# A change to a kernel

A Trainium2 kernel in raw Bass. Each change is traced through the code before it is run; then its result is given, and at the end why.

## The inputs

From the reference program:

~~~python
D_MODEL = 1024
BATCH = 1
SEQ = 256
DEPTH = 2
N_MEM = 256
EPS = 1e-6
A_WIDTH = D_MODEL // 2
A_CONV = 3
B_HEADS = 8
B_HEAD_DIM = D_MODEL // (2 * B_HEADS)
DILATED_PATTERN = ((128, 1), (512, 4), (2048, 16))
C_HEADS = 8
C_HEAD_DIM = D_MODEL // C_HEADS
C_CONV = 4
C_CHUNK = 64
X_HEADS = 4
X_HEAD_DIM = 64
D_FF = 2816
N_EXPERTS = 8
TOP_K = 2
D_FF_EXPERT = D_FF // 2
N_EVEN = (DEPTH + 1) // 2
N_ODD = DEPTH // 2
N_META = 16
BLOCK = 128
D_INNER = 2 * D_MODEL
SSD_HEAD_DIM = 64
SSD_HEADS = D_INNER // SSD_HEAD_DIM
SSD_GROUPS = 8
SSD_HEADS_PER_GROUP = SSD_HEADS // SSD_GROUPS
SSD_STATE = 128
CONV_WIDTH = 4
CONV_DIM = D_INNER + 2 * SSD_GROUPS * SSD_STATE
ATTN_HEAD_DIM = 64
ATTN_Q_HEADS = D_MODEL // ATTN_HEAD_DIM
ATTN_KV_HEADS = ATTN_Q_HEADS // 4
ATTN_REP = ATTN_Q_HEADS // ATTN_KV_HEADS
D_ATTN = ATTN_Q_HEADS * ATTN_HEAD_DIM
D_KV = ATTN_KV_HEADS * ATTN_HEAD_DIM
WINDOW = 128
ROPE_THETA = 10000.0
N_BRANCH = 2
D_FF_2 = 4 * D_MODEL
def setup_inputs(seed=0):
    out = dict(first_inputs(seed))
    for name, value in second_inputs(seed + 1).items():
        if name != "x":
            out[name + "_2"] = value
    return out
def setup_inputs(seed=0):
    import zlib
    import numpy as np
    out = dict(_drawn_inputs(seed))
    spreads = {}
    factors = {'norm_xattn': 8.0,
     'ev_k_norm': 2.894,
     'xa_q_norm': 2.935,
     'norm1_g_2': 3.955,
     'b_gate_2': 8.0,
     'conv_b_2': 8.0,
     'd_skip_2': 64.0,
     'ssd_norm_g_2': 5.996,
     'q_norm_g_2': 8.0,
     'k_norm_g_2': 8.0,
     'sinks_2': 26.243,
     'norm2_g_2': 2.953}
    for name, (base, spread) in spreads.items():
        noise = np.random.default_rng([zlib.crc32(name.encode()), seed]).standard_normal(out[name].shape)
        drawn = base * np.exp(spread * noise) if base else spread * noise
        out[name] = jnp.asarray(drawn.astype(out[name].dtype))
    for name, factor in factors.items():
        out[name] = (out[name] * factor).astype(out[name].dtype)
    return out
~~~

## The kernel

This version passes the check below. Parts that the changes do not touch are left out, as marked.

~~~python
from contextlib import ExitStack
import numpy as np
import concourse.bass as bass
from concourse import mybir
F32 = mybir.dt.float32
F32R = mybir.dt.float32r
U32 = mybir.dt.uint32
ALU = mybir.AluOpType
ACT = mybir.ActivationFunctionType
AX_X = mybir.AxisListType.X
P = 128
D = 1024
# ... lines 13 to 24 left out
DELTA_LEVELS = 7
# ... lines 26 to 28 left out
SSD_HEADS, SSD_GROUPS, SSD_R, SSD_P = 32, 8, 4, 64
# ... lines 30 to 68 left out
def plan_stream():
    plan, order = {}, []
    for name, kind, size in STREAM:
# ... lines 72 to 93 left out
        plan[name] = segs
# ... lines 95 to 98 left out
    for seg in order:
# ... lines 100 to 102 left out
        seg.unit_base, seg.part_base, seg.slot_base = units_before, parts_before, slots_before
# ... lines 104 to 133 left out
    for seg, after in zip(order, order[1:] + [None]):
        seg.after = after
# ... lines 136 to 138 left out
    return plan, order, slots_before
def split_segment(seg, n):
    a = Segment(seg.name, n, seg.slots, seg.units, seg.unit0)
    b = Segment(seg.name, seg.iters - n, seg.slots, seg.units, 0)
    for s, done in ((a, 0), (b, n)):
# ... lines 144 to 147 left out
        s.unit_base = seg.unit_base + done * len(seg.units)
        s.part_base = seg.part_base + done * seg.parts
        s.slot_base = seg.slot_base + done * len(seg.slots)
    a.after, b.after = b, seg.after
# ... lines 152 to 167 left out
    at, out = 0, {}
# ... lines 169 to 174 left out
        self.sem, self.base = sem, 0
    def at(self, n):
        return self.base + n
# ... lines 178 to 181 left out
        self.sem, self.count = sem, 0
# ... lines 183 to 186 left out
class Program:
    def __init__(self, nc, ctx, block, upto):
        self.nc, self.ctx, self.block, self.upto = nc, ctx, block, upto
        self.counts = {}
        self.plan, self.order, self.n_slots = plan_stream()
        end = self.order[-1]
        if end.iters > 1:
            self.plan[end.name] = self.order[-1:] = list(split_segment(end, end.iters - 1))
            self.plan[end.name][1].unit0 = (end.iters - 1) * len(end.units)
# ... lines 196 to 200 left out
        self.unit_free = self.sem("unit_free")
# ... lines 202 to 224 left out
        self.ps = ctx.enter_context(nc.psum_tensor("ps", [P, 8, 512], F32))
    def sem(self, name):
        return self.ctx.enter_context(self.nc.semaphore(name))
    def counted(self, name):
        if name not in self.counts:
            self.counts[name] = Counted(self.sem(name))
        return self.counts[name]
    def par(self, name, first=0, n=1):
        at = self.par_at[name][0] + first
# ... lines 234 to 237 left out
        at, size = self.con_at[name]
# ... lines 239 to 256 left out
    def stage_end(self):
        self.stages += 1
        goal = 3 * self.stages
        for start in (self.block.tensor, self.block.scalar, self.block.vector):
            @start
            def _(eng):
                eng.drain().then_inc(self.stage_done, 1)
                eng.wait_ge(self.stage_done, goal)
# ... lines 265 to 270 left out
def at_dyn(view, first, n, size=None):
    return view[:, first:first + n] if isinstance(first, int) else view[:, bass.ds(first, n)]
# ... lines 273 to 296 left out
def gemm(p, name, xs, T, act_unit=None, dve_unit=None, signals=(), pair=lambda j: j % 2, before=None,
         act_late=None):
    for seg in p.plan[name]:
        nu = len(seg.units)
        @p.block.tensor
        def _(pe):
            def body(i):
                for j, unit in enumerate(seg.units):
                    number = seg.unit_base + j + 1
                    if number > 2:
                        pe.wait_ge(p.unit_free, i * nu + (number - 2))
                    used = sorted({c[0] for chunk in unit for c in chunk})
                    for s in used:
# ... lines 310 to 313 left out
                        for w, parts in ((p.w_high, (0, 1)), (p.w_low, (0,))):
                            if w is p.w_low and s in seg.first_used[j]:
                                pe.wait_ge(p.split, number)
                            for c, chunk in enumerate(unit):
                                for n, (slot, k, col, xk, which) in enumerate(chunk):
                                    if slot != s:
                                        continue
                                    for x in parts:
                                        if before is not None and w is p.w_high and x == 0:
                                            before(pe, i, j, n)
                                        mm = pe.matmul(p.ps[:, 2 * pair(j) + c, 0:T], w[:, b, col:col + P], xs[which][x][:, xk, 0:T],
# ... lines 325 to 328 left out
        for unit_fn, split_fn, start in ((act_unit, round_slot, p.block.scalar), (dve_unit, rest_slot, p.block.vector)):
            @start
            def _(eng):
                def body(i):
                    for j, unit in enumerate(seg.units):
# ... lines 334 to 340 left out
                        if unit_fn is not None:
                            eng.wait_ge(p.part_done, i * seg.parts + (seg.part_base + seg.part_end[j]))
                            unit_fn(eng, i, i * nu + (seg.unit0 + j), j, p.ps[:, 2 * pair(j):2 * pair(j) + len(unit), 0:T])
# ... lines 344 to 350 left out
    for name, n in signals:
        p.counted(name).close(n)
def take_copy(p, dst, T, per=2, func=ACT.Copy):
    def unit(act, i, u, j, bank):
        act.activation(at_dyn(dst, per * u, per)[:, :, 0:T], bank, func).then_inc(p.unit_free, 1)
    return unit
def take_add(p, dst, T, per):
    def unit(dve, i, u, j, bank):
        out = at_dyn(dst, per * u, per)[:, :, 0:T]
        dve.tensor_tensor(out, bank, out, ALU.add).then_inc(p.unit_free, 1)
    return unit
def split_activations(p, src, n, T, dst=None):
    high, low = dst or (p.high[:, 0:n, 0:T], p.low[:, 0:n, 0:T])
    done = p.counted("high_ready")
    @p.block.scalar
    def _(act):
        for k in range(0, n, 4):
            m = min(4, n - k)
            act.activation(high[:, k:k + m], src[:, k:k + m], ACT.Copy).then_inc(done.sem, 1)
    @p.block.vector
    def _(dve):
        for c, k in enumerate(range(0, n, 4)):
            m = min(4, n - k)
            dve.wait_ge(done.sem, done.at(c + 1))
            dve.tensor_tensor(low[:, k:k + m], src[:, k:k + m], high[:, k:k + m].bitcast(F32), ALU.subtract)
    done.close(-(-n // 4))
    p.stage_end()
    return [(high, low)]
def norm(p, src, gain, gain0, T):
    sq = p.u[:, :, 0:T]
    half = KD // 2
    squares, sums, means, roots = (p.counted(n) for n in ("squares_ready", "sums_ready", "means_ready", "roots_ready"))
    normed, high = p.counted("normed"), p.counted("high_ready")
    @p.block.scalar
    def _(act):
        act.activation(sq[:, 0:half], src[:, 0:half, 0:T], ACT.Square).then_inc(squares.sem, 1)
        act.wait_ge(means.sem, means.at(1))
        act.activation(p.rstd[:, 0:T], p.rstd[:, 0:T], ACT.Sqrt).then_inc(roots.sem, 1)
        for c in range(2):
            act.wait_ge(normed.sem, normed.at(c + 1))
            act.activation(p.high[:, c * half:(c + 1) * half, 0:T], p.u[:, c * half:(c + 1) * half, 0:T], ACT.Copy).then_inc(high.sem, 1)
    @p.block.tensor
    def _(pe):
        pe.wait_ge(squares.sem, squares.at(2))
        for k in range(KD):
            mm = pe.matmul(p.ps[:, 7, 0:T], p.con("ones"), sq[:, k], start=(k == 0), stop=(k == KD - 1))
        mm.then_inc(sums.sem, 1)
    @p.block.vector
    def _(dve):
        dve.tensor_tensor(sq[:, half:], src[:, half:KD, 0:T], src[:, half:KD, 0:T], ALU.mult).then_inc(squares.sem, 1)
        dve.wait_ge(sums.sem, sums.at(1))
        dve.tensor_scalar(p.rstd[:, 0:T], p.ps[:, 7, 0:T], 1.0 / D, EPS, ALU.mult, ALU.add).then_inc(means.sem, 1)
        dve.wait_ge(roots.sem, roots.at(1))
        p.dve_steps.link(dve, dve.reciprocal(p.rstd[:, 0:T], p.rstd[:, 0:T]))
        for k in range(KD):
            ins = dve.scalar_tensor_tensor(p.u[:, k, 0:T], src[:, k, 0:T], p.par(gain, gain0 + k), p.rstd[:, 0:T], ALU.mult, ALU.mult)
            if k % half == half - 1:
                ins.then_inc(normed.sem, 1)
        for c in range(2):
            dve.wait_ge(high.sem, high.at(c + 1))
            ks = slice(c * half, (c + 1) * half)
            dve.tensor_tensor(p.low[:, ks, 0:T], p.u[:, ks, 0:T], p.high[:, ks, 0:T].bitcast(F32), ALU.subtract)
    for s, n in ((squares, 2), (sums, 1), (means, 1), (roots, 1), (normed, 2), (high, 2)):
        s.close(n)
    p.stage_end()
    return [(p.high, p.low)]
def head_norm(p, x, gains, T, heads, scale, eps, group=1):
# ... lines 418 to 422 left out
    squares, sums, means, roots, inverse, spread, scaled = (p.counted(s) for s in (
# ... lines 424 to 427 left out
    def _(act):
        for b, (c, m) in enumerate(pieces):
            if b >= 2:
                act.wait_ge(sums.sem, sums.at(b - 1))
            act.activation(sq[:, 4 * (b % 2):4 * (b % 2) + m], x[:, c:c + m], ACT.Square).then_inc(squares.sem, 1)
        act.wait_ge(means.sem, means.at(1))
        act.activation(rstd, rstd, ACT.Sqrt).then_inc(roots.sem, 1)
# ... lines 435 to 452 left out
    def _(dve):
        dve.wait_ge(sums.sem, sums.at(len(pieces)))
        dve.tensor_scalar(rstd, p.ps[0:rows, 7, 0:T], scale, eps, ALU.mult, ALU.add).then_inc(means.sem, 1)
        if heads == 2:
            dve.tensor_copy(picks.rearrange("r (c m) -> r c m", m=P // 2), p.con("ident", n=rows, rows=rows)[:, :, None].to_broadcast([rows, rows, P // 2]))
        dve.wait_ge(roots.sem, roots.at(1))
        dve.reciprocal(rstd, rstd).then_inc(inverse.sem, 1)
        for g in range(ng):
            dve.wait_ge(spread.sem, spread.at(g + 1))
            for c in range(g * group, (g + 1) * group):
                ins = dve.scalar_tensor_tensor(x[:, c], x[:, c], gains[c], p.ps[:, g % 7, 0:T], ALU.mult, ALU.mult)
            ins.then_inc(scaled.sem, 1)
    for s, k in ((squares, len(pieces)), (sums, len(pieces)), (means, 1), (roots, 1), (inverse, 1), (spread, ng), (scaled, ng)):
        s.close(k)
    p.stage_end()
def to_tokens(p, src, n_chunks, tiles, dst, T):
    groups = [(i, o, n, c, min(4, n_chunks - c)) for i, (o, n) in enumerate(tiles) for c in range(0, n_chunks, 4)]
    turned, moved = p.counted("turned"), p.counted("moved")
    @p.block.tensor
    def _(pe):
        for g, (i, o, n, c0, m) in enumerate(groups):
            if g >= 4:
                pe.wait_ge(moved.sem, moved.at(g - 3))
            for c in range(m):
                mm = pe.transpose(p.ps[0:n, 4 + g % 4, c * P:(c + 1) * P], src[:, c0 + c, o:o + n], p.con("ident"))
            mm.then_inc(turned.sem, 1)
    @p.block.scalar
    def _(act):
        for g, (i, o, n, c0, m) in enumerate(groups):
            act.wait_ge(turned.sem, turned.at(g + 1))
            act.activation(dst[0:n, i, c0 * P:(c0 + m) * P], p.ps[0:n, 4 + g % 4, 0:m * P], ACT.Copy).then_inc(moved.sem, 1)
    turned.close(len(groups))
    moved.close(len(groups))
    p.stage_end()
def from_tokens(p, src, dst, tiles):
    groups = [(i, o, n, c) for i, (o, n) in enumerate(tiles) for c in (0, 4)]
    turned, moved = p.counted("turned"), p.counted("moved")
    @p.block.tensor
    def _(pe):
        pe.wait_ge(p.loaded, p.n_loads)
        for g, (i, o, n, c0) in enumerate(groups):
            if g >= 4:
                pe.wait_ge(moved.sem, moved.at(g - 3))
            for c in range(4):
                mm = pe.transpose(p.ps[:, 4 + g % 4, c * P:c * P + n], src[0:n, i, (c0 + c) * P:(c0 + c + 1) * P],
                                  p.con("ident", n=n, rows=n))
            mm.then_inc(turned.sem, 1)
    @p.block.scalar
    def _(act):
        for g, (i, o, n, c0) in enumerate(groups):
            act.wait_ge(turned.sem, turned.at(g + 1))
            bank = p.ps[:, 4 + g % 4, :].rearrange("p (c t) -> p c t", t=P)
            act.activation(dst[:, c0:c0 + 4, o:o + n], bank[:, :, 0:n], ACT.Copy).then_inc(moved.sem, 1)
    turned.close(len(groups))
    moved.close(len(groups))
    p.stage_end()
def attention(p, items, scale, at):
    masked, at = p.area(at, 3, L2)
    probs, at = p.area(at, 4, L2)
    turned_p, at = p.area(at, 3, 3, P)
    small, at = p.area(at, 4, 8)
    names = ("scores_ready", "masked_ready", "exp_ready", "probs_ready", "probs_turned", "turned_ready", "heads_ready", "heads_moved")
    scores, mask_ok, exp_ok, prob_ok, turn_ok, tcopy_ok, head_ok, moved = (p.counted(n) for n in names)
# ... lines 516 to 579 left out
    def _(act):
# ... lines 581 to 591 left out
        def do_copy(i):
# ... lines 593 to 596 left out
            bank = p.ps[:, 3 + i % 3, 0:3 * P].rearrange("p (n t) -> p n t", t=P)
# ... lines 598 to 604 left out
            for r, (n, m, rows) in enumerate(runs):
                ins = act.activation(turned_p[0:rows, i % 3, n:m, 0:t["nq"]], bank[0:rows, n:m, 0:t["nq"]], ACT.Copy)
# ... lines 607 to 621 left out
    p.stage_end()
# ... lines 623 to 634 left out
def layer_even(p):
    T = SEQ
    proj, at = p.area(p.a0, 24, T)
    padded, at = p.area(at, 4, T + A_CONV - 1)
    cat, at = p.area(at, 8, T)
    v_tok, at = p.area(at, 2, 512)
    x = norm(p, p.h, "norm_mix", 0, T)
    gemm(p, "ev_in", x, T, act_unit=take_copy(p, proj, T))
    p.stage_end()
    gb, gc, xc, q, k, v = (proj[:, 4 * i:4 * i + 4] for i in range(6))
    @p.block.vector
    def _(dve):
        dve.memset(padded[:, :, 0:A_CONV - 1], 0.0)
        p.dve_steps.link(dve, dve.tensor_tensor(padded[:, :, A_CONV - 1:], gc, xc, ALU.mult))
        for c in range(4):
            w = lambda j: p.par("ev_conv", j * 4 + c)
            p.dve_steps.link(dve, dve.tensor_scalar(cat[:, c], padded[:, c, 0:T], w(0), None, ALU.mult))
            for j in range(1, A_CONV):
                p.dve_steps.link(dve, dve.scalar_tensor_tensor(cat[:, c], padded[:, c, j:j + T], w(j), cat[:, c], ALU.mult, ALU.add))
        dve.tensor_tensor(cat[:, 0:4], cat[:, 0:4], gb, ALU.mult)
# ... lines 655 to 658 left out
    gemm(p, "ev_out", x, T, dve_unit=take_add(p, p.h, T, 2))
    p.stage_end()
def memory_heads(p, layer):
    T = SEQ
    kv, at = p.area(p.a0, 4, T)
    x = norm(p, p.mem, "norm_mem", KD * layer, T)
    gemm(p, f"xa_kv{layer}", x, T, act_unit=take_copy(p, kv, T))
    p.stage_end()
    k = p.mem_k[:, 2 * layer:2 * layer + 2]
    @p.block.scalar
    def _(act):
        p.act_steps.link(act, act.activation(k, kv[:, 0:2], ACT.Copy))
    head_norm(p, k, [p.par("xa_k_norm", layer)] * 2, T, 2, 1.0 / 64, EPS)
    to_tokens(p, kv[:, 2:4], 2, TILES1, p.mem_v[:, 2 * layer:2 * layer + 2], T)
def cross_attention(p, layer):
    T = SEQ
    q, at = p.area(p.a0, 2, T)
    o, at = p.area(at, 2, T)
    x = norm(p, p.h, "norm_xattn", KD * layer, T)
    gemm(p, f"xa_q{layer}", x, T, act_unit=take_copy(p, q, T))
    p.stage_end()
# ... lines 680 to 684 left out
    gemm(p, f"xa_o{layer}", x, T, dve_unit=take_add(p, p.h, T, 2))
    p.stage_end()
def gated_hidden(p, hidden, silu, prod, kt, weight=None):
    T = SEQ
    gated, product, high = p.counted("gate_ready"), p.counted("product_ready"), p.counted("high_ready")
    up = p.counted("up_ready")
    def act_unit(act, i, u, j, bank):
        if j >= kt:
            return
        act.activation(silu[:, j % 2], bank[:, 0], ACT.Silu).then_inc(gated.sem, 1)
        act.wait_ge(product.sem, u + product.at(1))
        act.activation(chunk(0, u, j), prod[:, j % 2], ACT.Copy).then_inc(high.sem, 1)
    def chunk(part, u, j):
        return (at_dyn(hidden[part], u, 1) if weight is None else hidden[part][:, j:j + 1])[:, 0]
    def dve_unit(dve, i, u, j, bank):
        top = bank[:, 1]
        if weight is not None:
            dve.tensor_tensor(prod[:, j % 2], top, at_dyn(weight, i, 1)[:, 0], ALU.mult).then_inc(up.sem, 1)
# ... lines 703 to 707 left out
        dve.tensor_tensor(chunk(1, u, j), prod[:, j % 2], chunk(0, u, j).bitcast(F32), ALU.subtract).then_inc(p.unit_free, 1)
    return act_unit, dve_unit
def dense_ffn(p):
    T, kt = SEQ, D_FF // P
    hidden, at = p.split_area(p.a0, kt, T)
    silu, at = p.area(at, 2, T)
    prod, at = p.area(at, 2, T)
    x = norm(p, p.h, "norm_ffn", 0, T)
    act_unit, dve_unit = gated_hidden(p, hidden, silu, prod, kt)
    gemm(p, "ff_gu", x, T, act_unit, dve_unit, [("gate_ready", kt), ("product_ready", kt), ("high_ready", kt)])
    p.stage_end()
    gemm(p, "ff_down", [hidden], T, dve_unit=take_add(p, p.h, T, 1))
    p.stage_end()
def conv_silu(p, name, dst, T, weights, w0, n_chunks, bias, b0, units, at):
    padded, at = p.area(at, 4, T + 3)
    acc, at = p.area(at, 4, T)
    step = p.counted("conv_step")
    unit_base = p.plan[name][0].unit_base
    @p.block.vector
    def _(dve):
        p.dve_steps.link(dve, dve.memset(padded[:, :, 0:3], 0.0))
    def act_unit(act, i, u, j, bank):
        b = 2 * (j % 2)
        act.activation(padded[:, b:b + 2, 3:3 + T], bank, ACT.Copy)
        for c in range(2):
            w = p.par_dyn(weights, 2 * u + (w0 + 3 * n_chunks + c))
            if bias is None:
                ins = act.activation(acc[:, b + c], bank[:, c], ACT.Copy, scale=w)
            else:
                ins = act.activation(acc[:, b + c], bank[:, c], ACT.Identity, scale=w, bias=p.par_dyn(bias, 2 * u + (b0 + c)))
        ins.then_inc(p.unit_free, 1)
    def act_late(act, u, j):
        b = 2 * (j % 2)
        act.wait_ge(step.sem, 6 * u + step.at(6))
        act.activation(at_dyn(dst, 2 * u, 2)[:, :, 0:T], acc[:, b:b + 2], ACT.Silu)
    def dve_unit(dve, i, u, j, bank):
        b = 2 * (j % 2)
        dve.wait_ge(p.unit_free, u + (unit_base + 1))
# ... lines 746 to 751 left out
    return dict(act_unit=act_unit, dve_unit=dve_unit, signals=[("conv_step", 6 * units)], act_late=act_late)
def layer_odd(p):
    T, H = SEQ, C_HEADS
    qkv, at = p.area(p.a0, 24, T)
    x = norm(p, p.h, "norm_mix", KD, T)
    rows, at = p.area(at, 8, T)
    top = at
    small_ok = p.counted("small_ready")
# ... lines 760 to 762 left out
    def _(pe):
        for s in range(2):
            for k in range(KD):
                mm = pe.matmul(p.ps[0:H, 6 + s, 0:T], p.par("od_small", 16 * k + 8 * s, 8), p.u[:, k, 0:T], start=(k == 0), stop=(k == KD - 1))
        mm.then_inc(small_ok.sem, 1)
# ... lines 768 to 770 left out
    def _(dve):
        p.dve_steps.link(dve, dve.tensor_scalar(t[0], t[1], na, -1.0, ALU.mult, ALU.mult))
        for c in range(2):
            s = slice(c * DELTA_CHUNK, (c + 1) * DELTA_CHUNK)
            dve.tensor_tensor_scan(gcum[:, s], t[0][:, s], t[0][:, s], 0.0, ALU.add, ALU.bypass)
    p.stage_end()
    conv = conv_silu(p, "od_in", qkv, T, "od_conv", 0, 24, None, 0, 12, top)
    segs = p.plan["od_in"]
    p.plan["od_qkv"], p.plan["od_gate"] = ([s] for s in split_segment(segs[0], 3))
    gemm(p, "od_qkv", x, T, **conv)
    p.stage_end()
    q, k, v = qkv[:, 0:8], qkv[:, 8:16], qkv[:, 16:24]
    head_norm(p, qkv[:, 0:16], [C_DIM ** -0.5] * 8 + [1.0] * 8, T, 1, 1.0, EPS)
    out, at = p.area(top, 8, T)
    state, at = p.area(at, 8, C_DIM)
    cols, at = p.area(at, 2, 5, H)
# ... lines 787 to 790 left out
    gate, _ = p.area(keep, 8, T)
    gemm(p, "od_gate", x, T, act_unit=take_copy(p, gate, T, func=ACT.Silu))
    p.stage_end()
    @p.block.vector
    def _(dve):
        dve.tensor_tensor(out, out, gate, ALU.mult)
    p.stage_end()
    x = split_activations(p, out, 8, T)
    gemm(p, "od_out", x, T, dve_unit=take_add(p, p.h, T, 2))
    p.stage_end()
def softplus_rows(p, bank, bias, a_log, t, na, also=None):
    ready, args, tables = p.counted("small_ready"), p.counted("softplus_arg_ready"), p.counted("softplus_table_ready")
    @p.block.vector
    def _(dve):
        link = p.dve_steps.link
        dve.wait_ge(ready.sem, ready.at(1))
        link(dve, dve.tensor_scalar(t[0], bank, bias, None, ALU.add))
        link(dve, dve.tensor_scalar(t[1], t[0], -1.0, None, ALU.mult))
        dve.tensor_tensor(t[1], t[0], t[1], ALU.min).then_inc(args.sem, 1)
        dve.wait_ge(tables.sem, tables.at(1))
        dve.tensor_scalar(t[2], t[1], 1.0, None, ALU.add).then_inc(args.sem, 1)
        dve.wait_ge(tables.sem, tables.at(2))
        link(dve, dve.scalar_tensor_tensor(t[4], t[2], -1.0, t[1], ALU.add, ALU.subtract))
        link(dve, dve.reciprocal(t[2], t[2]))
        link(dve, dve.tensor_tensor(t[4], t[4], t[2], ALU.mult))
        link(dve, dve.tensor_tensor(t[3], t[3], t[4], ALU.subtract))
        link(dve, dve.scalar_tensor_tensor(t[1], t[0], 0.0, t[3], ALU.max, ALU.add))
    @p.block.scalar
    def _(act):
        act.wait_ge(ready.sem, ready.at(1))
        if also is not None:
            act.activation(also[0], also[1], ACT.Sigmoid)
        act.activation(na, a_log, ACT.Exp)
        act.wait_ge(args.sem, args.at(1))
        act.activation(t[1], t[1], ACT.Exp).then_inc(tables.sem, 1)
        act.wait_ge(args.sem, args.at(2))
        act.activation(t[3], t[2], ACT.Ln).then_inc(tables.sem, 1)
# ... lines 828 to 830 left out
def delta_chunk(p, c, q, k, v, beta, gcum, out, cols, state, at):
# ... lines 832 to 834 left out
    R, at = big(at)
    DT, at = big(at)
    X, at = big(at)
    Tm, at = big(at)
    Um, at = big(at)
    NT, at = big(at)
    CT, at = big(at)
    S = state[:, :, 0:C_DIM]
    banks = lambda b, m=2: p.ps[:, b:b + m, :].rearrange("p b (h t) -> p (b h) t", t=n)
    pe_ok, act_ok, dve_ok = p.counted("products_ready"), p.counted("scalar_ready"), p.counted("vector_ready")
# ... lines 845 to 847 left out
    L, G = DELTA_LEVELS, H // 2
    groups = [slice(g * G, (g + 1) * G) for g in range(2)]
    pe_end, act_end, dve_end = 2 + 4 * L, 1 + 2 * L, 3 + 4 * L
    @p.block.tensor
    def _(pe):
# ... lines 853 to 865 left out
        for l in range(L):
            for g in range(2):
                pe.wait_ge(dve_ok.sem, dve_ok.at(4 + 4 * l + g))
                for h in range(g * G, (g + 1) * G):
                    mm = pe.matmul(banks(0)[:, h], CT[:, h], Tm[:, h], start=True, stop=True)
                mm.then_inc(pe_ok.sem, 1)
            for g in range(2):
                pe.wait_ge(act_ok.sem, act_ok.at(2 + 2 * l + g))
                for h in range(g * G, (g + 1) * G):
# ... lines 875 to 908 left out
    def _(dve):
# ... lines 910 to 924 left out
        def level_ct(l, g):
            level = p.con("levels", l * P, P)[:, None, :].to_broadcast([P, G, n])
# ... lines 927 to 973 left out
    p.stage_end()
def moe(p):
    T, E = SEQ, N_EXPERTS
    combine, at = p.area(p.a0, E, T)
    hidden, at = p.split_area(at, D_FFE // P, T)
    silu, at = p.area(at, 2, T)
    prod, at = p.area(at, 2, T)
    lg, at = p.area(at, 2, 8 * 8)
    comb_rows, at = p.area(at, 1, T)
    x = norm(p, p.h, "norm_ffn", KD, T)
    logits, exps, weighed, rows_ok = (p.counted(s) for s in ("logits_ready", "router_exp_ready", "weights_ready", "weight_rows_ready"))
    @p.block.tensor
    def _(pe):
        for i in range(2):
            for k in range(KD):
                mm = pe.matmul(p.ps[:, 4 + i, 0:E], p.u[:, k, i * P:(i + 1) * P], p.par("router", 8 * k, 8), start=(k == 0), stop=(k == KD - 1))
            mm.then_inc(logits.sem, 1)
        pe.wait_ge(weighed.sem, weighed.at(2))
        for i in range(2):
            mm = pe.transpose(p.ps[0:E, 6, i * P:(i + 1) * P], lg[:, i, 56:64], p.con("ident"))
        mm.then_inc(logits.sem, 1)
        pe.wait_ge(rows_ok.sem, rows_ok.at(1))
        for e in range(E):
            mm = pe.matmul(p.ps[:, e, 0:T], p.con("ident", first=e, n=1, rows=E).to_broadcast([E, P]), comb_rows[0:E, 0], start=True, stop=True)
        mm.then_inc(logits.sem, 1)
# ... lines 999 to 1008 left out
            link(dve, dve.tensor_copy(idx, p.indices[:, i]))
            dve.tensor_tensor(diff, top[:, 1:2], top[:, 0:1], ALU.subtract).then_inc(exps.sem, 1)
            dve.wait_ge(exps.sem, exps.at(2 * i + 2))
            link(dve, dve.tensor_scalar(w1, w2, 1.0, None, ALU.add))
            link(dve, dve.reciprocal(w1, w1))
            link(dve, dve.tensor_tensor(w2, w2, w1, ALU.mult))
            a, b = lg[:, i, 32:40], lg[:, i, 40:48]
            dve.tensor_scalar(a, p.con("iota"), idx[:, 0:1], w1, ALU.is_equal, ALU.mult)
            link(dve, dve.tensor_scalar(b, p.con("iota"), idx[:, 1:2], w2, ALU.is_equal, ALU.mult))
            dve.tensor_tensor(lg[:, i, 56:64], a, b, ALU.add).then_inc(weighed.sem, 1)
    @p.block.scalar
    def _(act):
        for i in range(2):
            act.wait_ge(exps.sem, exps.at(2 * i + 1))
            act.activation(lg[:, i, 26:27], lg[:, i, 24:25], ACT.Exp).then_inc(exps.sem, 1)
        act.wait_ge(logits.sem, logits.at(3))
        act.activation(comb_rows[0:E, 0], p.ps[0:E, 6, 0:T], ACT.Copy).then_inc(rows_ok.sem, 1)
        act.wait_ge(logits.sem, logits.at(4))
        act.activation(combine, p.ps[:, :, 0:T], ACT.Copy)
    logits.close(4)
    exps.close(4)
    weighed.close(2)
    rows_ok.close(1)
    p.stage_end()
    seg = p.plan["moe"][0]
    kt, nu = D_FFE // P, len(seg.units)
    act_unit, gate_dve = gated_hidden(p, hidden, silu, prod, kt, combine)
    def act_fn(act, i, u, j, bank):
        if j < kt:
            act_unit(act, i, i * kt + j, j, bank)
    def dve_fn(dve, i, u, j, bank):
        if j < kt:
            gate_dve(dve, i, i * kt + j, j, bank)
        else:
            m = j - kt
            dve.tensor_tensor(p.h[:, m, 0:T], bank[:, 0], p.h[:, m, 0:T], ALU.add).then_inc(p.unit_free, 1)
    def before(pe, i, j, k):
        if j == kt and k >= kt - 2:
            pe.wait_ge(p.unit_free, i * nu + (seg.unit_base + k + 1))
    n = kt * N_EXPERTS
    gemm(p, "moe", [x[0], hidden], T, act_fn, dve_fn, [("gate_ready", n), ("product_ready", n), ("high_ready", n), ("up_ready", n)],
         pair=lambda j: moe_pair(j, kt, nu), before=before)
    p.stage_end()
def moe_pair(j, kt, nu):
    return 2 if j == nu - 1 else j % 2
def layer_two(p, l):
    T = L2
    xs, at = p.area(p.a0, 32, T)
    rows, at = p.area(at, 2, T)
    at_q = at
    x = norm(p, p.h, "norm1", KD * l, T)
    small_ok = p.counted("small_ready")
    H = SSD_HEADS
    dt, acum = rows[0:H, 0], rows[0:H, 1]
    tmp, _ = p.area(at_q, 5, T)
    t = [tmp[0:H, 0], dt, tmp[0:H, 1], tmp[0:H, 2], tmp[0:H, 3]]
    na = tmp[0:H, 4, 0:1]
    @p.block.tensor
    def _(pe):
        for k in range(KD):
            mm = pe.matmul(p.ps[0:H, 7, 0:T], p.par("w_dt", (l * KD + k) * H, H), p.u[:, k, 0:T], start=(k == 0), stop=(k == KD - 1))
        mm.then_inc(small_ok.sem, 1)
    softplus_rows(p, p.ps[0:H, 7, 0:T], p.par("dt_bias", l)[0:H], p.par("a_log", l)[0:H], t, na)
    @p.block.vector
    def _(dve):
        p.dve_steps.link(dve, dve.tensor_scalar(t[0], dt, na, -1.0, ALU.mult, ALU.mult))
        for o, n in CHUNKS2:
            dve.tensor_tensor_scan(acum[:, o:o + n], t[0][:, o:o + n], t[0][:, o:o + n], 0.0, ALU.add, ALU.bypass)
    p.stage_end()
    conv = conv_silu(p, f"xbc{l}", xs, T, "conv_w", l * CONV2 * 32, 32, "conv_b", l * 32, 16, at_q)
    gemm(p, f"xbc{l}", x, T, **conv)
    p.stage_end()
    ssd(p, l, xs, dt, acum, at_q)
    y = xs[:, 0:16]
    z, at = p.area(p.a0 + 16 * T, 16, T)
# ... lines 1084 to 1090 stand in the diff
        for c in range(2):
# ... lines 1092 to 1101 stand in the diff
    x = split_activations(p, y, 16, T, y_split)
    merged, _ = p.area(p.a0, 8, T)
    def gated_unit(dve, i, u, j, bank):
        dve.tensor_tensor(at_dyn(merged, u, 1), bank, at_dyn(gates, u, 1), ALU.mult).then_inc(p.unit_free, 1)
    gemm(p, f"ssd_down{l}", x, T, dve_unit=gated_unit)
    p.stage_end()
    at = p.a0 + 8 * T
    o, at = p.area(at, 8, T)
    kd, at = p.area(at, 4, T)
    v_tok, at = p.area(at, 3, 256)
    rot, at = p.area(at, 2, T)
    k = kv[:, 0:2]
    qk, _ = p.area(p.a0 + 48 * T, 10, T)
    head_norm(p, qk, [p.par("q_norm", l)] * 8 + [p.par("k_norm", l)] * 2, T, 2, 1.0 / 64, EPS)
    rotary(p, qk, 10, T)
    @p.block.scalar
    def _(act):
        for h in range(KV_HEADS):
            lo = 64 * (h % 2)
            for half in range(2):
                act.activation(kd[64 * half:64 * half + 64, h], k[lo:lo + 64, h // 2], ACT.Copy)
    to_tokens(p, kv[:, 2:4], 2, CHUNKS2, v_tok, T)
    items = []
    for h in range(ATTN_HEADS):
        lo, g = 64 * (h % 2), h // 4
        for i, (first, nq) in enumerate(CHUNKS2):
            nk = first + nq
            items.append(dict(
                nq=nq, nk=nk, tiles=CHUNKS2[:i + 1], part=lo, sink=p.par("sinks", l * 16 + h)[0:nq],
                mask=p.con("window", i * L2, nk, rows=nq), q=q[lo:lo + 64, h // 2, first:first + nq], k=kd[lo:lo + 64, g, 0:nk],
                v=[v_tok[0:m, n, 64 * g:64 * g + 64] for n, (_, m) in enumerate(CHUNKS2[:i + 1])],
                out=o[lo:lo + 64, h // 2, first:first + nq]))
    attention(p, items, ATTN_DIM ** -0.5, at)
    product = p.counted("gated_product_ready")
    def merge_unit(dve, i, u, j, bank):
        dve.tensor_tensor(rot, bank, gates[:, 2 * u + 8:2 * u + 10], ALU.mult).then_inc(product.sem, 1)
        dve.wait_ge(product.sem, product.at(u + 1))
        m = merged[:, 2 * u:2 * u + 2]
        dve.tensor_tensor(m, m, rot, ALU.add).then_inc(p.unit_free, 1)
        dve.wait_ge(p.unit_free, p.plan[f"attn_down{l}"][0].unit_base + u + 1)
    x = split_activations(p, o, 8, T)
    gemm(p, f"attn_down{l}", x, T, dve_unit=merge_unit, signals=[("gated_product_ready", 4)])
    p.stage_end()
    x = split_activations(p, merged, 8, T)
    gemm(p, f"w_o{l}", x, T, dve_unit=take_add(p, p.h, T, 2))
    p.stage_end()
def rotary(p, x, n, T):
    swapped, rotated = p.counted("swapped"), p.counted("rotated")
    tmp = p.work[:, 0:4 * T].rearrange("p (k t) -> p k t", t=T)
    pairs = n // 2
    @p.block.tensor
    def _(pe):
        for b in range(pairs):
            if b >= 4:
                pe.wait_ge(rotated.sem, rotated.at(b - 3))
            for c in range(2):
                mm = pe.matmul(p.ps[:, 2 * (b % 4) + c, 0:T], p.con("swap"), x[:, 2 * b + c], start=True, stop=True)
            mm.then_inc(swapped.sem, 1)
    @p.block.vector
    def _(dve):
        wide = lambda name: p.con(name)[:, None, :].to_broadcast([P, 2, T])
        for b in range(pairs):
            pair = x[:, 2 * b:2 * b + 2]
            dve.wait_ge(swapped.sem, swapped.at(b + 1))
            t = tmp[:, 2 * (b % 2):2 * (b % 2) + 2]
            dve.tensor_tensor(t, p.ps[:, 2 * (b % 4):2 * (b % 4) + 2, 0:T], wide("sin"), ALU.mult).then_inc(rotated.sem, 1)
            p.dve_steps.link(dve, dve.tensor_tensor(pair, pair, wide("cos"), ALU.mult))
            dve.tensor_tensor(pair, pair, t, ALU.add)
    swapped.close(pairs)
    rotated.close(pairs)
    p.stage_end()
def ssd(p, l, xs, dt, acum, at):
    H, R, G = SSD_HEADS, SSD_R, SSD_GROUPS
    state, at = p.area(at, H * SSD_P)
    xdt, at = p.area(at, H * SSD_P)
    xdec = p.work[:, 0:H * SSD_P]
    b_tok, at = p.area(at, G * P)
    cols, at = p.area(at, 5, H)
    arg, at = p.area(at, 2, R, P)
    eR, at = p.area(at, 2, R, P)
    mt, at = p.area(at, 2, R, P)
    dt_t, ac_t, dec, gl, dd = (cols[:, i] for i in range(5))
    B, C = xs[:, 16:24], xs[:, 24:32]
    pe_ok, act_ok, dve_ok = p.counted("products_ready"), p.counted("scalar_ready"), p.counted("vector_ready")
    for ci, (o, n) in enumerate(CHUNKS2):
        last = ci == 2
        @p.block.tensor
        def _(pe):
            pe.transpose(p.ps[0:n, 0, 0:H], dt[:, o:o + n], p.con("ident", n=H, rows=H))
            pe.transpose(p.ps[0:n, 0, H:2 * H], acum[:, o:o + n], p.con("ident", n=H, rows=H))
            pe.matmul(p.ps[:, 1, 0:H], acum[:, o + n - 1:o + n].to_broadcast([H, P]), p.con("ident", n=H, rows=H), start=True, stop=True).then_inc(pe_ok.sem, 1)
            for b in range(4):
                for c in range(4):
                    mm = pe.transpose(p.ps[0:n, 2 + b, c * P:(c + 1) * P], xs[:, 4 * b + c, o:o + n], p.con("ident"))
            mm.then_inc(pe_ok.sem, 1)
            for b in range(2):
                for c in range(4):
                    mm = pe.transpose(p.ps[0:n, 6 + b, c * P:(c + 1) * P], B[:, 4 * b + c, o:o + n], p.con("ident"))
            mm.then_inc(pe_ok.sem, 1)
        @p.block.vector
        def _(dve):
            link = p.dve_steps.link
            dve.wait_ge(pe_ok.sem, pe_ok.at(1))
            dve.tensor_copy(dt_t[0:n], p.ps[0:n, 0, 0:H])
            dve.tensor_copy(ac_t[0:n], p.ps[0:n, 0, H:2 * H])
            link(dve, dve.tensor_copy(gl, p.ps[:, 1, 0:H]))
            dve.tensor_tensor(dec[0:n], gl[0:n], ac_t[0:n], ALU.subtract).then_inc(dve_ok.sem, 1)
            dve.wait_ge(pe_ok.sem, pe_ok.at(2))
            wide = lambda x: x[:, :, None].to_broadcast([n, H, SSD_P])
            rows = lambda x: x[0:n].rearrange("p (h d) -> p h d", d=SSD_P)
            link(dve, dve.tensor_tensor(rows(xdt), p.ps[0:n, 2:6, :].rearrange("p b (h d) -> p (b h) d", d=SSD_P), wide(dt_t[0:n]), ALU.mult))
            if not last:
                dve.wait_ge(act_ok.sem, act_ok.at(1))
                dve.tensor_tensor(rows(xdec), rows(xdt), wide(dec[0:n]), ALU.mult)
        @p.block.scalar
        def _(act):
            act.wait_ge(dve_ok.sem, dve_ok.at(1))
            act.activation(dec[0:n], dec[0:n], ACT.Exp).then_inc(act_ok.sem, 1)
            act.activation(gl, gl, ACT.Exp)
            act.wait_ge(pe_ok.sem, pe_ok.at(3))
            act.activation(b_tok[0:n].rearrange("p (b t) -> p b t", t=512), p.ps[0:n, 6:8, :], ACT.Copy)
        pe_ok.close(3)
        dve_ok.close(1)
        act_ok.close(1)
        p.stage_end()
        decays, cbs, ys, sts = (p.counted(s) for s in ("decay_rows_ready", "cb_ready", "y_ready", "state_ready"))
        args, exps, mts, ctaken, ytaken = (p.counted(s) for s in ("decay_args_ready", "decay_exp_ready", "mt_ready", "c_scaled_ready", "y_taken"))
        @p.block.tensor
        def _(pe):
            def first(g):
                if g >= 2:
                    pe.wait_ge(exps.sem, exps.at(g - 1))
                    pe.wait_ge(mts.sem, mts.at(g - 1))
                for r in range(R):
                    mm = pe.matmul(p.ps[:, g % 2, r * P:r * P + n], p.con("ident", first=4 * g + r, n=1, rows=H).to_broadcast([H, P]),
                                   acum[:, o:o + n], start=True, stop=True)
                mm.then_inc(decays.sem, 1)
                pe.matmul(p.ps[0:n, 2 + g % 2, 0:n], B[:, g, o:o + n], C[:, g, o:o + n], start=True, stop=True).then_inc(cbs.sem, 1)
            def second(g):
                pe.wait_ge(mts.sem, mts.at(g + 1))
                if ci:
                    pe.wait_ge(ctaken.sem, ctaken.at(g + 1))
                if g >= 2:
                    pe.wait_ge(ytaken.sem, ytaken.at(g - 1))
                for r in range(R):
                    h = 4 * g + r
                    lo = 64 * (r % 2)
                    out = p.ps[lo:lo + 64, 4 + g % 2, (r // 2) * P:(r // 2) * P + n]
                    mm = pe.matmul(out, xdt[0:n, h * 64:(h + 1) * 64], mt[0:n, g % 2, r, 0:n], start=True, stop=(ci == 0))
                    if ci:
                        mm = pe.matmul(out, state[:, h * 64:(h + 1) * 64], eR[:, g % 2, r, 0:n], start=False, stop=True)
# ... lines 1253 to 1263 stand in the diff
                act.wait_ge(decays.sem, decays.at(g + 1))
                if g >= 2:
                    act.wait_ge(ys.sem, ys.at(g - 1))
                bank = p.ps[:, g % 2, :].rearrange("p (r t) -> p r t", t=P)[:, :, 0:n]
                act.wait_ge(args.sem, args.at(g + 1))
                if ci:
                    act.activation(eR[:, g % 2, :, 0:n], bank, ACT.Exp)
                act.activation(arg[0:n, g % 2, :, 0:n], arg[0:n, g % 2, :, 0:n], ACT.Exp).then_inc(exps.sem, 1)
            for g in range(G):
                early(g)
        @p.block.vector
        def _(dve):
            def early(g):
                dve.wait_ge(decays.sem, decays.at(g + 1))
                bank = p.ps[0:n, g % 2, :].rearrange("p (r t) -> p r t", t=P)
                for r in range(R):
                    ins = dve.scalar_tensor_tensor(arg[0:n, g % 2, r, 0:n], bank[:, r, 0:n], ac_t[0:n, 4 * g + r:4 * g + r + 1],
                                                   p.con("below")[0:n, 0:n], ALU.subtract, ALU.add)
                ins.then_inc(args.sem, 1)
            def middle(g):
                dve.wait_ge(exps.sem, exps.at(g + 1))
                dve.wait_ge(cbs.sem, cbs.at(g + 1))
                cb = p.ps[0:n, 2 + g % 2, 0:n][:, None, :].to_broadcast([n, R, n])
                dve.tensor_tensor(mt[0:n, g % 2, :, 0:n], arg[0:n, g % 2, :, 0:n], cb, ALU.mult).then_inc(mts.sem, 1)
                if ci:
                    dve.tensor_tensor(eR[:, g % 2, :, 0:n], eR[:, g % 2, :, 0:n], C[:, g, o:o + n][:, None, :].to_broadcast([P, R, n]),
                                      ALU.mult).then_inc(ctaken.sem, 1)
            def late(g):
                dve.wait_ge(ys.sem, ys.at(g + 1))
                for c in range(2):
                    x = xs[:, 2 * g + c, o:o + n]
                    ins = dve.scalar_tensor_tensor(x, x, p.par("d_skip", l * 16 + 2 * g + c), p.ps[:, 4 + g % 2, c * P:c * P + n], ALU.mult, ALU.add)
                if not last:
                    st = state[:, g * 256:(g + 1) * 256]
                    new = p.ps[:, 6 + g % 2, 0:256]
                    if ci:
                        s4 = st.rearrange("p (r d) -> p r d", d=SSD_P)
                        p.dve_steps.link(dve, dve.tensor_tensor(s4, s4, gl[:, 4 * g:4 * g + 4][:, :, None].to_broadcast([P, R, SSD_P]), ALU.mult))
                        ins = dve.tensor_tensor(st, st, new, ALU.add)
                    else:
# ... lines 1304 to 1313 stand in the diff
            s.close(G)
        if ci:
            ctaken.close(G)
        p.stage_end()
def mlp_two(p, l):
    T = L2
    hidden, at = p.split_area(p.a0, FF2 // P, T)
    relu, at = p.area(at, 2, T)
    square, at = p.area(at, 4, T)
    x = norm(p, p.h, "norm2", KD * l, T)
    seg = p.plan[f"up{l}"][0]
    squared, high = p.counted("squares_ready"), p.counted("high_ready")
    def act_unit(act, i, u, j, bank):
        b = 2 * (j % 2)
        act.activation(relu, bank, ACT.Relu).then_inc(p.unit_free, 1)
        act.wait_ge(squared.sem, u + squared.at(1))
        act.activation(at_dyn(hidden[0], 2 * u, 2), square[:, b:b + 2], ACT.Copy).then_inc(high.sem, 1)
    def dve_unit(dve, i, u, j, bank):
        b = 2 * (j % 2)
        dve.wait_ge(p.unit_free, u + (seg.unit_base + 1))
        dve.tensor_tensor(square[:, b:b + 2], relu, relu, ALU.mult).then_inc(squared.sem, 1)
        dve.wait_ge(high.sem, u + high.at(1))
        dve.tensor_tensor(at_dyn(hidden[1], 2 * u, 2), square[:, b:b + 2], at_dyn(hidden[0], 2 * u, 2).bitcast(F32), ALU.subtract)
    gemm(p, f"up{l}", x, T, act_unit, dve_unit, [("squares_ready", 16), ("high_ready", 16)])
    p.stage_end()
    gemm(p, f"down{l}", [hidden], T, dve_unit=take_add(p, p.h, T, 1))
    p.stage_end()
def build(nc, weights, params, consts, x, mem, meta, out, upto=10):
    with ExitStack() as ctx:
        block = None
        p = Program(nc, ctx, block, upto)
        p.mem_k, at = p.area(0, 4, SEQ)
        p.mem_v, at = p.area(at, 4, SEQ)
        first_a0 = at
        tok_in, at = p.area(at, 4, D)
        meta_tok, at = p.area(at, 1, D)
        p.mem, at = p.area(at, KD, SEQ)
        mem_end = at
        p.block = ctx.enter_context(nc.Block())
        p.n_loads = 16 * 5
        @p.block.sync
        def _(sp):
            sp.dma_start(p.consts[:], consts).then_inc(p.loaded, 16)
            sp.dma_start(tok_in[:, 0:2], x[0].rearrange("(i p) d -> p i d", p=P)).then_inc(p.loaded, 16)
            sp.dma_start(tok_in[:, 2:4], mem[0].rearrange("(i p) d -> p i d", p=P)).then_inc(p.loaded, 16)
            sp.dma_start(p.params[:], params).then_inc(p.loaded, 16)
            sp.dma_start(meta_tok[0:N_META, 0], meta).then_inc(p.loaded, 16)
            for seg in p.order:
                def body(i):
                    n = len(seg.slots)
                    for j, cols in enumerate(seg.slots):
                        s = seg.ring[j]
                        if seg.ring_free0[j] > 0:
                            sp.wait_ge(p.split, i * n + seg.ring_free0[j])
                        index = i * n + (seg.slot_base + j)
                        src = weights[index] if isinstance(index, int) else weights[bass.ds(index, 1)].rearrange("a p c -> (a p) c")
                        sp.dma_start(p.ring[:, s, 0:cols], src[:, 0:cols]).then_inc(p.full[s], 16)
                repeat(sp, seg.iters, body)
        first = p.order[0]
        @p.block.scalar
        def _(act):
            round_slot(p, act, first, 0, 0)
        @p.block.vector
        def _(dve):
            rest_slot(p, dve, first, 0, 0)
        x_tiles = ((0, P), (P, P))
        from_tokens(p, tok_in[:, 0:2], p.h, x_tiles)
        from_tokens(p, tok_in[:, 2:4], p.mem, x_tiles)
        p.a0 = first_a0
        meta_h = ctx.enter_context(nc.sbuf_tensor("meta_h", [P, KD, N_META], F32))
        from_tokens(p, meta_tok, meta_h, ((0, N_META),))
        for layer in range(2):
            memory_heads(p, layer)
        stages = [
            lambda: layer_even(p), lambda: cross_attention(p, 0), lambda: dense_ffn(p),
# ... lines 1389 to 1392 left out
        T = SEQ
        first = 0
        if upto > 6:
            @p.block.vector
            def _(dve):
                p.dve_steps.link(dve, dve.tensor_copy(p.u[:, :, 0:SEQ], p.h[:, :, 0:SEQ]))
                dve.tensor_copy(p.h[:, :, N_META:L2], p.u[:, :, 0:SEQ])
                dve.tensor_copy(p.h[:, :, 0:N_META], meta_h[:])
            p.stage_end()
# ... lines 1402 to 1406 left out
        res, _ = p.area(0, 2, D)
        to_tokens(p, p.h, KD, ((first, P), (first + P, P)), res, T)
        @p.block.sync
        def _(sp):
            sp.wait_ge(p.stage_done, 3 * p.stages)
            sp.dma_start(out[0].rearrange("(i p) d -> p i d", p=P), res).then_inc(p.stored, 16)
            sp.wait_ge(p.stored, 16)
def pack_weights(a):
    _, order, n_slots = plan_stream()
    w = np.zeros((n_slots, P, SLOT), np.asarray(a["x"]).dtype)
    at = 0
# ... lines 1418 to 1551 left out
~~~

## The check

Each version is built for the chip and then run in the instruction-level simulator with its race detector on. The run must end, and the outputs must be finite and agree with the reference within bounds. A version can fail by a data race, a semaphore race, a deadlock, NaN or inf, wrong values, a read of memory that it has not written, or a refusal by the build. The simulator fills memory that was never written with NaN and refuses most reads of bytes that still belong to an earlier tile. The race detector takes semaphore waits and drains, with what follows from them, as order. Queue order serves between TensorE's matmuls and transposes, except in the row-tile case below; on another engine it does not order a compute instruction's write after an earlier compute instruction's read, whatever the distance. It also counts as data races, when nothing orders them, two engines on one PSUM bank and 32-partition quadrant, reads included; two matmuls from different row tiles of one tiling mode into one bank and quadrant; and two Pool instructions in which different Q7 cores both read or both write the same 16 partitions, the cores being counted from each operand's start partition. A wait on an engine's compute instruction covers its earlier compute instructions. Most reads of SBUF or PSUM bytes last written under another tensor's name are refused, padding included.

## Change 1, to the kernel above

~~~diff
--- before.py
+++ after.py
@@ -1084,7 +1084,12 @@
     q, at = p.area(p.a0 + 48 * T, 8, T)
     kv, at = p.area(at, 4, T)
     gates, at = p.area(at, 16, T)
-    gemm(p, f"z{l}", x, T, act_unit=take_copy(p, z, T, func=ACT.Silu))
+    z_base = p.plan[f"z{l}"][0].unit_base
+    def y_unit(dve, i, u, j, bank):
+        dve.wait_ge(p.unit_free, u + (z_base + 1))
+        pair = at_dyn(y, 2 * u, 2)
+        dve.tensor_tensor(pair, pair, at_dyn(z, 2 * u, 2), ALU.mult)
+    gemm(p, f"z{l}", x, T, act_unit=take_copy(p, z, T, func=ACT.Silu), dve_unit=y_unit)
     gemm(p, f"q{l}", x, T, act_unit=take_copy(p, q, T))
     gemm(p, f"kv{l}", x, T, act_unit=take_copy(p, kv, T))
     def gate_unit(act, i, u, j, bank):
@@ -1092,10 +1097,6 @@
             ins = act.activation(at_dyn(gates, 2 * u + c, 1)[:, 0], bank[:, c], ACT.Sigmoid, bias=p.par_dyn("b_gate", 2 * u + (l * 16 + c)))
         ins.then_inc(p.unit_free, 1)
     gemm(p, f"gate{l}", x, T, act_unit=gate_unit)
-    p.stage_end()
-    @p.block.vector
-    def _(dve):
-        dve.tensor_tensor(y, y, z, ALU.mult)
     p.stage_end()
     head_norm(p, y, [p.par("ssd_norm", l * 16 + c) for c in range(16)], T, 1, 1.0 / 256, EPS, group=2)
     y_split, _ = p.split_area(p.a0 + 16 * T, 16, T)
@@ -1253,11 +1254,11 @@
                 if not last:
                     mm = pe.matmul(p.ps[:, 6 + g % 2, 0:256], b_tok[0:n, g * P:(g + 1) * P], xdec[0:n, g * 256:(g + 1) * 256], start=True, stop=True)
                 mm.then_inc(ys.sem, 1)
-            for g in range(G + 1):
+            for g in range(G + 2):
                 if g < G:
                     first(g)
-                if g:
-                    second(g - 1)
+                if g >= 2:
+                    second(g - 2)
         @p.block.scalar
         def _(act):
             def early(g):
@@ -1304,10 +1305,10 @@
                         ins = dve.tensor_copy(st, new)
                 ins.then_inc(ytaken.sem, 1)
             for g in range(G + 2):
+                if 1 <= g <= G:
+                    middle(g - 1)
                 if g < G:
                     early(g)
-                if 1 <= g <= G:
-                    middle(g - 1)
                 if g >= 2:
                     late(g - 2)
         for s in (decays, cbs, ys, args, exps, mts, ytaken):
~~~

### Trace

1. Hunks in order.
 - Hunk 1 gives the `z{l}` gemm a `dve_unit`, `y_unit`. It touches `unit_free`, `part_done` on Vector, `y` (read and written) and `z` (read).
 - Hunk 2 removes one `p.stage_end()` and the whole-tile multiply `y *= z`. One `stage_end` remains before `head_norm`.
 - Hunk 3 changes the TensorE order in `ssd`: `second(g - 2)` replaces `second(g - 1)`, over 10 trips. It touches banks 0-7, `mt`, `eR`, `state` and the sems `decays`, `cbs`, `ys`.
 - Hunk 4 moves `middle(g - 1)` before `early(g)` on Vector. It touches `arg`, `mt`, `eR`, banks 0-3 and the sems `args`, `mts`, `ctaken`.

2. Does `y_unit` read `z` after it is written? ScalarE writes `at_dyn(dst, per * u, per)` with per = 2 and puts `.then_inc(p.unit_free, 1)` on that instruction. Vector waits `u + (z_base + 1)`. At u = 0 the goal is z_base+1, which is the increment of the first z unit. At u = 3 it is z_base+4, with chunks 6-7 written. At u = 7 it is z_base+8, with chunks 14-15. The units sum to 16 chunks, as many as `z` and `y` hold. If the plan has several segments, `u` carries `seg.unit0 + j` and the base is that of segment 0, so the count still runs on. The increments in z, q, kv and gate all come from ScalarE in order, so no other engine's increment can satisfy the wait. This closes on the `then_inc` in `take_copy`.

3. Do the bytes of `y` and `z` collide with anything in flight? `y` is `xs[:, 0:16]`, from a0 to a0+16T. `z` is a0+16T to a0+32T, over the old B and C, and `ssd` ends with `stage_end` before it. q, kv and gates start at a0+48T. TensorE reads `x`, which is `p.high`/`p.low`. Each `y_unit` trip touches its own pair, in place in one instruction. The next reader of `y` is `head_norm`, and the next writer of z's bytes is `y_split`; both follow the remaining `stage_end`, whose Vector `drain()` covers all eight multiplies. The last writes of `y` in `ssd` (`late`) precede the last chunk's `stage_end`. Removing the extra stage loses no order, because each multiply has its own wait for its `z`.

4. Can the new wait on Vector deadlock the weight pipeline? Vector blocks at unit u until ScalarE finishes unit u. That needs `part_done` for unit u, hence TensorE's `pe.wait_ge(p.split, number)` for unit u, hence Vector's split of that unit. The splitting lines 334-340 are left out, but the gemm calls `unit_fn` after them and first waits `part_done` for the same unit. That wait passes only when TensorE has ended unit u, so the splits for u are already made. After it, ScalarE's unit u needs no more than that same `part_done`, plus whatever rounding stands before it. `dve_unit` in `mlp_two` makes the same kind of wait, `u + (seg.unit_base + 1)`, with ScalarE freeing the bank, so this adds no new kind of edge. TensorE does not wait for the multiply, and `y_unit` never reads the bank, so early reuse of the bank is harmless to it.

5. Operands: `pair` and the z slice are both fp32 [P, 2, T] in SBUF at partition 0. The operation is a legal Vector op. The ranges reach chunk 15 at most.

6. Progress of the new `ssd` order, first trips.
 - TensorE: first(0) and first(1) need nothing. first(2) needs exps 1 and mts 1. second(0) needs mts 1 and, for ci > 0, ctaken 1.
 - Vector: early(0); middle(0) waits exps 1 and cbs 1; early(1) waits decays 2; middle(1) waits exps 2; early(2) waits decays 3; late(0) waits ys 1.
 - ScalarE: exp 0 after args 1, exp 1 after args 2, exp 2 after decays 3, ys 1 and args 3.
 
 middle(0) releases first(2), which gives decays 3, and then second(0) gives ys 1. early(2) gives args 3, and exp 2 runs. No circle appears.

7. Middle trip g = 5. first(5) needs exps 4 and mts 4, from middle(3) in Vector trip 4. second(3) needs mts 4 and ytaken 2, the latter from late(1) in Vector trip 3. Vector trip 5: middle(4) needs exps 5; exp 4 needs ys 3, which is second(2) in TensorE trip 4, and args 5 from Vector trip 4. early(5) needs decays 6; late(3) needs ys 4. Every dependency points to an earlier trip or earlier in the same one.
 Last trips: TensorE 8 and 9 run second(6) with mts 7 and second(7) with mts 8. Vector 8 runs middle(7) and late(6); Vector 9 runs late(7). ScalarE's exp 7 needs ys 6, from second(5) in TensorE trip 7. All eight increments of each semaphore occur, matching `s.close(G)`.

8. Is `mt[:, g % 2]` overwritten while the now later second(g-2) reads it? middle(g) waits exps g+1. ScalarE's early(g) had waited `ys.at(g - 1)`, the end of second(g-2). For g = 2, exp 2 follows ys 1 and middle(2) follows exp 2. It closes there. `eR[:, g % 2]` has the same guard, since ScalarE writes it after that wait, and second(g-2) itself had waited ctaken g-1.

9. Is `arg[:, g % 2]` safe when early(g) rewrites it after middle(g-2) read it on the same engine? On Vector, queue order does not serve for a write after a read. early(g) waits `decays.at(g + 1)`, and first(g) had waited `mts.at(g - 1)`, the end of middle(g-2). For g = 2: mts 1, then decays 3. Closed. The swapped neighbours middle(g-1) and early(g) use opposite halves: middle(4) uses half 0, early(5) half 1.

10. PSUM banks.
 - Bank g%2: Vector's early(g) reads it, ScalarE reads it only after `args.at(g + 1)`, and TensorE rewrites it in first(g+2) after exps g+1. The next Vector read, early(g+2), follows that matmul.
 - Bank 2+g%2: middle(g) reads after cbs g+1; first(g+2) waits mts g+1.
 - Banks 4+g%2 and 6+g%2: late(g) reads after ys g+1; second(g+2) waits `ytaken.at(g + 1)`. For second(2) that is ytaken 1, from late(0).
 
 first(g) and second(g-2) write disjoint banks, and the matmul sequence inside each function is unchanged. Accumulation groups are still opened and closed one at a time in each output: the reorder places no matmul between a `start=True` and its `stop=True`.

11. State: second(g) reads group g before late(g) rewrites it, guarded by ys g+1. The scale and add in `late` keep their link. `C` is read by middle(g) and not written within `ssd`; of `xs`, `late` writes only `xs[:, 0:16]`.

12. Weighing. No fault turned up. The riskiest new access is second(g-2) reading `mt`/`eR` one trip later, and it is closed by `act.wait_ge(ys.sem, ys.at(g - 1))` ahead of `exps`. For the z change the closing line is `dve.wait_ge(p.unit_free, u + (z_base + 1))`. What remains open is the left-out slot splitting in `gemm`. The forecast is that the version passes.

Verdict before the run: it passes the check (chance of passing: 91 in 100).

### Result

The version passed the check.

## Why change 1 passed

A near version failed with a semaphore race:

~~~text
SemaphoreRace: Activation (I-11459) increments semaphore 104:unit_free from 256 to 257 and is not ordered after PE (I-11301)'s wait for it >= 256, which can be met by DVE (I-11230) (incremented it to 256) and also by this update: on hardware the wait may pass after either.
~~~

From that version to this one:

~~~diff
--- before.py
+++ after.py
@@ -1085,12 +1085,10 @@
     kv, at = p.area(at, 4, T)
     gates, at = p.area(at, 16, T)
-    silu_ready = p.counted("z_ready")
-    def z_unit(act, i, u, j, bank):
-        act.activation(at_dyn(z, 2 * u, 2), bank, ACT.Silu).then_inc(silu_ready.sem, 1)
+    z_base = p.plan[f"z{l}"][0].unit_base
     def y_unit(dve, i, u, j, bank):
-        dve.wait_ge(silu_ready.sem, u + silu_ready.at(1))
+        dve.wait_ge(p.unit_free, u + (z_base + 1))
         pair = at_dyn(y, 2 * u, 2)
-        dve.tensor_tensor(pair, pair, at_dyn(z, 2 * u, 2), ALU.mult).then_inc(p.unit_free, 1)
-    gemm(p, f"z{l}", x, T, z_unit, y_unit, [("z_ready", 8)])
+        dve.tensor_tensor(pair, pair, at_dyn(z, 2 * u, 2), ALU.mult)
+    gemm(p, f"z{l}", x, T, act_unit=take_copy(p, z, T, func=ACT.Silu), dve_unit=y_unit)
     gemm(p, f"q{l}", x, T, act_unit=take_copy(p, q, T))
     gemm(p, f"kv{l}", x, T, act_unit=take_copy(p, kv, T))
~~~

The easiest place to break was the ownership of `unit_free`. The `z`, `q`, `kv` and `gate` gemms run with no `stage_end` between them, and TensorE waits `p.unit_free` for `number - 2`, so it can start a unit before the previous one is freed.

In the passing version all four gemms free their units on ScalarE: `take_copy` and `gate_unit` put `then_inc(p.unit_free, 1)` on the activation. The increments come from one engine in order, so only one can raise the count to a given value. `y_unit` waits for `u + (z_base + 1)` and increments nothing.

The near version let `y_unit` on Vector free the `z` units, while `q` was freed on ScalarE. The message names PE's wait for >= 256, DVE's increment to 256 and Activation's from 256 to 257. Likely these are the last `z` unit and the first `q` unit. ScalarE's first `q` increment needed only that unit's `part_done`, and nothing ordered it after Vector's last multiply. It could therefore stand in for Vector's increment and release TensorE early.

The deciding rule behind the message: an increment that could also meet a wait must be ordered after that wait or after the increments that the wait counted. No run of either version on a chip is shown.

The trace in hindsight. The forecast was right. Step 2 decided it: "The increments in z, q, kv and gate all come from ScalarE in order, so no other engine's increment can satisfy the wait." The near run confirms that this property matters, though step 12 ranked the `mt`/`eR` reuse as riskier. The recounts of `exps`, `mts`, `ys`, `ytaken` and `decays` for g = 2, 5 and 7 in steps 6 to 10 agree with the code. Step 4 rested partly on left-out splitting lines. The pass settles its deadlock doubt for the simulator only.

To carry over. When the freeing of a unit moves between engines in gemms that share one cumulative semaphore with no `stage_end` between them, check that the increments on both sides of each gemm boundary come from one engine in order, or are ordered by a wait.
